# A change to a kernel

A Trainium2 kernel in raw Bass. Each change is traced through the code before it is run; then its result is given, and at the end why.

## The inputs

From the reference program:

~~~python
D_MODEL = 1024
BATCH = 1
SEQ = 512
DEPTH = 2
HEAD_DIM = 64
N_A_LAYERS = DEPTH // 2
N_B_LAYERS = DEPTH - N_A_LAYERS
MEM_LEN = 256
MEM_HEADS = 4
MEM_W = MEM_HEADS * HEAD_DIM
CONV_W = D_MODEL - MEM_W
CONV_K = 31
NSA_HEADS = (D_MODEL - MEM_W) // HEAD_DIM
NSA_W = NSA_HEADS * HEAD_DIM
NSA_KV_GROUPS = 2
HEADS_PER_GROUP = NSA_HEADS // NSA_KV_GROUPS
CMP_L = 32
CMP_STRIDE = 16
CMP_HID = 256
SEL_L = 64
N_SEL = 16
WIN = 512
Q_BLOCK = 128
D_FF = 4 * D_MODEL
KV_W = 6 * NSA_KV_GROUPS * HEAD_DIM
A_IN_W = 2 * CONV_W + MEM_W
B_IN_W = NSA_W + MEM_W + 3 * NSA_HEADS
DEPTH_2 = 1
RWKV_HEADS = 8
RWKV_WIDTH = RWKV_HEADS * HEAD_DIM
ATT_Q_HEADS = 8
ATT_KV_HEADS = 2
ATT_GROUP = ATT_Q_HEADS // ATT_KV_HEADS
ATT_WIDTH = ATT_Q_HEADS * HEAD_DIM
KV_WIDTH = ATT_KV_HEADS * HEAD_DIM
WINDOW = 128
BLOCK = 128
DECAY_LORA = 32
ICLR_LORA = 32
GATE_LORA = 96
D_FF_2 = 2816
N_BRANCH = 2
RMS_EPS = 1e-6
GN_EPS = 64e-5
ATT_COLS = ATT_WIDTH + 2 * KV_WIDTH
DEPTH_3 = 1
CHUNK = 64
def setup_inputs(seed=0):
    out = dict(first_inputs(seed))
    for name, value in second_inputs(seed + 1).items():
        if name != "x":
            out[name + "_2"] = value
    for name, value in third_inputs(seed + 2).items():
        if name != "x":
            out[name + "_3"] = value
    return out
def setup_inputs(seed=0):
    import zlib
    import numpy as np
    out = dict(_drawn_inputs(seed))
    spreads = {}
    factors = {'b_gate_b': 8.0, 'cmp_pe_k': 3.62, 'b_ada_3': 4.495, 'ssm_d_3': 5.839, 'b_glu_3': 6.192}
    for name, (base, spread) in spreads.items():
        noise = np.random.default_rng([zlib.crc32(name.encode()), seed]).standard_normal(out[name].shape)
        drawn = base * np.exp(spread * noise) if base else spread * noise
        out[name] = __import__('jax').numpy.asarray(drawn.astype(out[name].dtype))
    for name, factor in factors.items():
        out[name] = (out[name] * factor).astype(out[name].dtype)
    return out
~~~

## The kernel

This version passes the check below. Parts that the changes do not touch are left out, as marked.

~~~python
from contextlib import ExitStack
from typing import Callable, NamedTuple
import numpy as np
import concourse.bass as bass
from concourse import mybir
F = mybir.dt.float32
R = mybir.dt.float32r
I32 = mybir.dt.int32
ALU = mybir.AluOpType
ACT = mybir.ActivationFunctionType
AX = mybir.AxisListType
MUL, ADD, SUB, MAX, MIN = ALU.mult, ALU.add, ALU.subtract, ALU.max, ALU.min
class Clock:
# ... lines 14 to 17 left out
    def up(self, *name):
        self.n += self.by
        if name:
            self.mark(*name)
        return self.sem, self.by
# ... lines 23 to 26 left out
    def at(self, *name):
        return self.sem, (self.of.get(name, 0) if Clock.draft else self.of[name])
# ... lines 29 to 32 left out
class Ring:
    def __init__(self, tiles, former=None, at=0):
        self.former, self.at = former, at
        self.tiles, self.keys, self.n, self.given, self.slot = tiles, [], 0, {}, {}
    def take(self, *key):
# ... lines 38 to 43 left out
        free = (None, 0) if i < m else self.given.get(self.keys[i - m], (None, 0))
# ... lines 45 to 48 left out
    def last(self, m):
        return [self.given.get(key, (None, 0)) for key in self.keys[self.n - m:self.n]]
    def room(self, *key):
        i, m = (0 if Clock.draft else self.keys.index(key)), len(self.tiles)
        return self.given.get(self.keys[i - m], (None, 0)) if i >= m else (None, 0)
    def last_of(self, tile):
        i = self.n - 1 - (self.n - 1 - tile) % len(self.tiles)
        return self.given.get(self.keys[i], (None, 0))
    def of(self, *key):
        return self.slot.get(key, self.tiles[0]) if Clock.draft else self.slot[key]
    def give(self, clock, *key):
        up = clock.up(*key)
# ... lines 61 to 67 left out
    def then_inc(self, sem, by):
        return self
IDLE = Idle()
class Seq:
    def __init__(self, eng):
        self.eng, self.met = eng, {}
    def wait_ge(self, sem, v):
        if v > self.met.get(id(sem), 0):
            self.met[id(sem)] = v
            if self.eng is not None:
                self.eng.wait_ge(sem, v)
# ... lines 79 to 91 left out
    def f(self, out, src, func, bias=None, scale=1.0, accum=None):
        if self.eng is None:
            return IDLE
        kw = {} if accum is None else {"accum_out": accum}
        if bias is not None:
            kw["bias"] = bias
        return self.eng.activation(out, src, func, scale=scale, **kw)
# ... lines 99 to 101 left out
    def ts(self, out, a, s1, op0, s2=None, op1=None):
        if self.eng is None:
            return IDLE
        if op1 is None:
            return self.eng.tensor_scalar(out, a, s1, None, op0)
        return self.eng.tensor_scalar(out, a, s1, s2, op0, op1)
# ... lines 108 to 140 left out
class Net:
    NRAW, NSPL, PIECES = 3, 3, 12
    def __init__(self, nc, ctx, A, out):
# ... lines 144 to 146 left out
        self.P, self.C, self.D, self.G = Clock(sem("pe")), Clock(sem("act")), Clock(sem("dve")), Clock(sem("pool"))
# ... lines 148 to 153 left out
        self.raw = [sb(f"raw{i}", [128, 2048]) for i in range(self.NRAW)]
        self.lent_base = -(-nc.sbuf_base // 32) * 32
        self.whi = [sb(f"whi{i}", [128, 2048], R) for i in range(self.NSPL)]
# ... lines 157 to 172 left out
        self.raw_in = [Clock(sem(f"raw_in{i}"), 16) for i in range(self.NRAW)]
# ... lines 174 to 180 left out
        self.clocks = [self.P, self.C, self.D, self.G, *self.raw_in, *self.x_in, *self.small_in.values(),
# ... lines 182 to 186 left out
        self.split_at, self.pair_at, self.out_at, self.pair_first, self.out_first = {}, {}, {}, {}, {}
# ... lines 188 to 210 left out
    def restart(self):
        for x in (*self.clocks, *self.rings):
            x.restart()
        self.n_load = self.n_split = self.n_piece = self.n_pair = self.n_outs = self.ada_n = self.ada_d = 0
    def load(self, kind, src, kt, nw, after, gain=None):
# ... lines 216 to 219 left out
        return i, self.raw[i % self.NRAW][:, 0:kt * nw].rearrange("p (k n) -> p k n", k=kt)
    def slab(self, W, r0, kt, c0, nw, after=None, gain=None):
# ... lines 222 to 226 left out
        hi, lo = (t[q // 4 % self.NSPL][:, 0:kt * nw].rearrange("p (k n) -> p k n", k=kt) for t in (self.whi, self.wlo))
# ... lines 228 to 232 left out
    def pieces(self, n, align=1):
        while self.n_piece % align:
            self.piece_free[self.n_piece] = self.free_piece(self.n_piece)
# ... lines 236 to 238 left out
    def free_piece(self, q):
        return self.piece_free.get(q - self.PIECES, (None, 0))
    def piece(self, tiles, q):
        t = tiles[q // 4 % self.NSPL][:, 512 * (q % 4):512 * (q % 4) + 512]
        return t.rearrange("p (k n) -> p k n", k=4)
    BLOCKS = "A11", "A12", "S1", "S2", "A22", "S4", "S3"
    OPENS, CLOSES = (0, 1, 2, 4), (1, 4, 5, 6)
    def block_of(self, s, name):
        w = self.raw[self.pair_at[s][0] % self.NRAW][:, :].rearrange("p (k n) -> p k n", k=8)
        at = dict(A11=w[:, 0:4, 0:128], A12=w[:, 4:8, 0:128], A21=w[:, 0:4, 128:256], A22=w[:, 4:8, 128:256])
        four = lambda t: t[:, :].rearrange("p (k n) -> p k n", k=4)
        at.update(S3=at["A21"], S1=four(self.sums_t[0]), S2=four(self.sums_t[1]), S4=four(self.sums_t[2]))
        return at[name]
    def token_block(self, n, k):
        if n in (3, 4, 6):
            i = (3, 4, 6).index(n)
            return self.tok_t["hi"][i][:, k, :], self.tok_t["lo"][i][:, k, :]
        row, c = {0: (k, 0), 1: (4 + k, 0), 2: (k, 256), 5: (4 + k, 256)}[n]
        return self.ah[:, row, c:c + 256], self.al[:, row, c:c + 256]
    def pair_pe(self, e, key, W, c0, after=None, first=False):
        P, C, D = self.P, self.C, self.D
        src = W[0:1024, c0:c0 + 256].rearrange("(k p) n -> p k n", p=128)
        i, _ = self.load("pairs", src, 8, 256, after)
        s, self.n_pair = self.n_pair, self.n_pair + 1
        q = self.pieces(7)
        self.pair_at[s] = i, q
        banks = []
        for n in range(3):
            bank, free = self.ps.take(key, n)
            e.wait_ge(*free)
            banks.append(bank)
        a, c, b, m = banks[0][:, 0:256], banks[0][:, 256:512], banks[1][:, 0:256], banks[2][:, 0:256]
        for n, out in enumerate((b, a, c, b, m, c, b)):
            e.wait_ge(*D.at("low", s, n))
            if first and n in (2, 3, 4, 6):
                e.wait_ge(*D.at(key[0], "tokens", n))
            if n == 3:
                e.wait_ge(*C.at(key, "P1"))
            elif n == 5:
                e.wait_ge(*C.at(key, "P5"))
            elif n == 6:
                e.wait_ge(*C.at(key, "U2"))
            hi, lo = self.piece(self.whi, q + n), self.piece(self.wlo, q + n)
            for k in range(4):
                xh, xl = self.token_block(n, k)
                e.mm(out, hi[:, k, :], xh, k == 0 and n in self.OPENS, False)
                e.mm(out, hi[:, k, :], xl, False, False)
                t = e.mm(out, lo[:, k, :], xh, False, k == 3 and n in self.CLOSES)
            t.then_inc(*P.up(key, "product", n))
            self.piece_free[q + n] = P.now()
    def pair_sums_pool(self, g, s):
        G, D, b = self.G, self.D, lambda name: self.block_of(s, name)
        used = lambda name: D.at("low", s - 1, self.BLOCKS.index(name)) if s else (None, 0)
        g.wait_ge(*used("S1"))
        g.tt(b("S1"), b("A22"), b("A21"), ADD).then_inc(*G.up("sum", s, "S1"))
        g.wait_ge(*G.now())
        g.tt(b("S3"), b("A11"), b("A21"), SUB).then_inc(*G.up("sum", s, "S3"))
        g.wait_ge(*used("S2"))
        g.tt(b("S2"), b("S1"), b("A11"), SUB).then_inc(*G.up("sum", s, "S2"))
        g.wait_ge(*used("S4"))
        g.wait_ge(*G.now())
        g.tt(b("S4"), b("A12"), b("S2"), SUB).then_inc(*G.up("sum", s, "S4"))
    def outs_pe(self, e, name, g, down, kt, n0, T):
        P, u = self.P, g % 2
        src = down[512 * g:512 * g + 128 * kt, 128 * n0:128 * n0 + 256].rearrange("(k p) n -> p k n", p=128)
        i, _ = self.load("outs", src, kt, 256, None)
        o, self.n_outs = self.n_outs, self.n_outs + 1
        q = self.pieces(2)
        self.out_at[o] = i, q
        for j in range(2):
            bank, free = self.ps.take((name, "down", g), n0 + j)
            e.wait_ge(*free)
            e.wait_ge(*self.G.at("out low", o, j))
            hi, lo = self.piece(self.whi, q + j), self.piece(self.wlo, q + j)
            for k in range(kt):
                if n0 + j == 0:
                    e.wait_ge(*self.D.at(name, "h", g, k))
                xh, xl = T["hh"][:, u, k, :], T["hl"][:, u, k, :]
                e.mm(bank[:, :], hi[:, k, :], xh, k == 0, False)
                e.mm(bank[:, :], hi[:, k, :], xl, False, False)
                t = e.mm(bank[:, :], lo[:, k, :], xh, False, k == kt - 1)
            t.then_inc(*P.up((name, "down", g), n0 + j))
            self.piece_free[q + j] = P.now()
    def outs_split_pool(self, g, o):
# ... lines 323 to 335 stand in the diff
            a.wait_ge(*self.free_piece(q + n))
            a.wait_ge(*(self.raw_in[i % self.NRAW].at(i) if name[0] == "A" else self.G.at("sum", s, name)))
            a.f(self.piece(self.whi, q + n), self.block_of(s, name), ACT.Copy).then_inc(*self.C.up("high", s, n))
            yield
    def pair_low_dve(self, d, s):
        i, q = self.pair_at.get(s, (0, 0))
        for n, name in enumerate(self.BLOCKS):
            d.wait_ge(*self.C.at("high", s, n))
            d.tt(self.piece(self.wlo, q + n), self.block_of(s, name), self.piece(self.whi, q + n).bitcast(F),
                 SUB).then_inc(*self.D.up("low", s, n))
            self.raw_free[i] = self.D.now()
            yield
    def pair_parts_act(self, a, key, m1, m2, free1, free2):
        P, C = self.P, self.C
        X, Y, Z = (self.ps.of(key, n) for n in range(3))
        a.wait_ge(*P.at(key, "product", 0))
        a.wait_ge(*free1)
        a.f(m1[:, 0:256], Y[:, 0:256], ACT.Copy).then_inc(*C.up(key, "P1"))
        yield
        a.wait_ge(*P.at(key, "product", 2))
        a.wait_ge(*free2)
        a.f(m2[:, 256:512], X[:, 256:512], ACT.Copy).then_inc(*C.up(key, "P5"))
        yield
        a.wait_ge(*P.at(key, "product", 3))
        a.f(m1[:, 256:512], Y[:, 0:256], ACT.Copy).then_inc(*C.up(key, "U2"))
        yield
        a.wait_ge(*P.at(key, "product", 4))
        a.f(m2[:, 0:256], Z[:, 0:256], ACT.Copy).then_inc(*self.ps.give(C, key, 2))
        C.mark(key, "P4")
        yield
    def pair_first_dve(self, d, key, m1):
        d.wait_ge(*self.C.at(key, "U2"))
        d.wait_ge(*self.P.at(key, "product", 5))
        d.tt(m1[:, :], m1[:, :], self.ps.of(key, 0)[:, :], ADD).then_inc(*self.ps.give(self.D, key, 0))
    def pair_second_dve(self, d, key, m2):
        d.wait_ge(*self.C.at(key, "P4"))
        d.wait_ge(*self.P.at(key, "product", 6))
        m = m2[:, :].rearrange("p (h t) -> p h t", h=2)
        u = self.ps.of(key, 1)[:, 0:256].unsqueeze(1).to_broadcast([128, 2, 256])
        d.tt(m, m, u, ADD).then_inc(*self.ps.give(self.D, key, 1))
    def token_values(self):
        v, w = self.tok_t["v"]
        return v[:, :, 0:256], v[:, :, 256:512], w[:, :, 0:256], w[:, :, 256:512]
    def token_value_act(self, a, name, k, src, shift):
        a.f(self.tok_t["v"][k // 4][:, k % 4, :], src, ACT.Identity, bias=shift).then_inc(*self.C.up(name, "token value", k))
    def token_sums_dve(self, d, name):
        D, (v11, v12, v21, v22) = self.D, self.token_values()
        d.wait_ge(*self.C.at(name, "token value", 7))
        d.tt(v11, v12, v11, SUB).then_inc(*D.up(name, "sum of tokens", 2))
        d.tt(v12, v22, v12, SUB).then_inc(*D.up(name, "sum of tokens", 6))
        d.wait_ge(*D.now())
        d.tt(v22, v22, v11, SUB).then_inc(*D.up(name, "sum of tokens", 3))
        d.wait_ge(*D.now())
        d.tt(v21, v21, v22, SUB).then_inc(*D.up(name, "sum of tokens", 4))
    def token_parts(self, n):
        v11, v12, v21, v22 = self.token_values()
        src = {2: v11, 3: v22, 4: v21, 6: v12}[n]
        if n == 2:
            return src, self.ah[:, 0:4, 256:512], self.al[:, 0:4, 256:512]
        i = (3, 4, 6).index(n)
        return src, self.tok_t["hi"][i][:, :, :], self.tok_t["lo"][i][:, :, :]
    def tokens_high_act(self, a, name, n):
        src, hi, _ = self.token_parts(n)
        a.wait_ge(*self.D.at(name, "sum of tokens", n))
        a.f(hi, src, ACT.Copy).then_inc(*self.C.up(name, "tokens", n))
    def tokens_low_dve(self, d, name, n):
        src, hi, lo = self.token_parts(n)
        d.wait_ge(*self.C.at(name, "tokens", n))
        d.tt(lo, src, hi.bitcast(F), SUB).then_inc(*self.D.up(name, "tokens", n))
    def barrier(self, e, own, name, banks=False):
        own.mark("end", name)
        for other in (self.P, self.C, self.D):
            if other is not own and (banks or own is not self.P):
                e.wait_ge(*other.at("end", name))
    def ended(self, name):
        return lambda: [x.at("end", name) for x in (self.P, self.C, self.D)]
    def sync(self, s):
        for i, (kind, src, kt, nw, after, gain) in enumerate(self.loads):
            slot = i % self.NRAW
            if i >= self.NRAW:
                s.wait_ge(*self.raw_free.get(i - self.NRAW, (None, 0)))
# ... lines 417 to 419 left out
            dst = self.raw[slot][:, 0:kt * nw].rearrange("p (k n) -> p k n", k=kt)
            if i in self.u_before:
                self.load_u(s, self.u_before[i])
            s.dma(dst, src).then_inc(*self.raw_in[slot].up(i))
# ... lines 424 to 427 left out
    def gpsimd(self, g):
        G, j, pair, outs, stick = self.G, 0, 0, 0, True
        for i, (kind, src, kt, nw, after, gain) in enumerate(self.loads):
# ... lines 431 to 433 left out
            if kind not in ("split", "pairs", "outs"):
                continue
            m, slot = kt * nw, i % self.NRAW
            for w in after() if after else ():
                g.wait_ge(*w)
            g.wait_ge(*self.raw_in[slot].at(i))
# ... lines 440 to 443 left out
            if kind == "outs":
                self.outs_split_pool(g, outs)
                self.raw_free[i] = G.now()
                outs += 1
                continue
            q = self.split_at[j]
            raw, hi, lo = self.raw[slot], self.whi[q // 4 % self.NSPL], self.wlo[q // 4 % self.NSPL]
            for p in range(q, q + 4):
                g.wait_ge(*self.free_piece(p))
            if gain:
                for k in range(0, kt, 4):
                    w = raw[:, nw * k:nw * k + 4 * nw].rearrange("p (k n) -> p k n", k=4)
                    g.tt(w, w, gain(k).unsqueeze(2).to_broadcast([128, 4, nw]), MUL).then_inc(*G.up())
                g.wait_ge(*G.now())
            for c in range(0, m, 1024):
                s = slice(c, min(c + 1024, m))
                g.ts(hi[:, s], raw[:, s], 1.0, MUL, 0.0, ADD).then_inc(*G.up())
            g.wait_ge(*G.now())
            for c in range(0, m, 512):
                s = slice(c, min(c + 512, m))
                g.tt(lo[:, s], raw[:, s], hi[:, s].bitcast(F), SUB).then_inc(*G.up())
# ... lines 465 to 505 left out
    def lin_opening(self, e, parts, act, high, low, order=range(8), unread=0):
# ... lines 507 to 515 left out
        for k in order:
            ah, al = act(k)
            e.wait_ge(*high(k))
# ... lines 519 to 587 left out
    def root_act(self, a, name, n, d, eps, after, ring=None):
# ... lines 589 to 612 left out
    def running_sum_pe(self, e, name, after, ring=None):
# ... lines 614 to 617 left out
    def roots_pe(self, e, name, after, by_token, ring=None):
# ... lines 619 to 708 left out
        C = self.C
# ... lines 710 to 808 left out
    def attention_pe(self, e, name, units, T, ready, streams={}, blocks=0, lag=0, rings=None):
        P, (sr, tr) = self.P, rings or (self.ps, self.ps)
        for s in range(len(units) // 2 + 3 + lag):
# ... lines 812 to 817 left out
            if s == 0:
                self.stream(e, banks[0], streams.get(0, 0))
# ... lines 820 to 826 left out
            if 0 <= i < len(units) and units[i].get("tail") and units[i]["o"][6]:
# ... lines 828 to 839 left out
            for i in (2 * s - 4, 2 * s - 3):
                if 0 <= i < len(units):
# ... lines 842 to 844 left out
                    if i % 2 == 0:
                        self.stream(e, bank, streams.get(s, 0))
# ... lines 847 to 857 left out
            for j in range(len(pair[0][1]["v"]) if pair else 0):
                for i, u in pair:
# ... lines 860 to 864 left out
                    if end:
                        t.then_inc(*P.up(name, "v", i))
                        if ends and not u.get("tail"):
# ... lines 868 to 870 left out
    def attention_act(self, a, name, units, T, out, blocks=0, lag=0, rings=None):
        C, (sr, tr) = self.C, rings or (self.ps, self.ps)
        for s in range(len(units) // 2 + 3 + lag):
            pair = [i for i in (2 * s - 2, 2 * s - 1) if 0 <= i < len(units)]
            for i in pair:
# ... lines 876 to 882 left out
                if units[i].get("sink") is not None:
# ... lines 884 to 902 left out
    def attention_dve(self, d, name, units, T, out=None, between=None, blocks=0, lag=0, rings=None):
        D, (sr, tr) = self.D, rings or (self.ps, self.ps)
        for s in range(len(units) // 2 + 3 + lag):
            if between:
                between()
            for i in (2 * s, 2 * s + 1):
                if i < len(units):
# ... lines 910 to 914 left out
                    d.red(nm, sr.of(name, "s", i)[:, 0:u["nk"]], MAX, negate=True).then_inc(
                        *(D.up(name, "max", i) if u.get("sink") is None else D.up()))
                    if u.get("sink") is not None:
# ... lines 918 to 928 left out
            if 0 <= i < len(units):
# ... lines 930 to 932 left out
                if u.get("sink") is not None:
# ... lines 934 to 936 left out
                if u.get("guard"):
# ... lines 938 to 1045 left out
        P, C, D = self.P, self.C, self.D
# ... lines 1047 to 1133 left out
        P, C, D = self.P, self.C, self.D
# ... lines 1135 to 1187 left out
        P, C, D = self.P, self.C, self.D
# ... lines 1189 to 1290 left out
        P, C, D = self.P, self.C, self.D
# ... lines 1292 to 1368 left out
            k = next(centred, -1)
            if k >= 0:
                self.centre_dve(d, "cvmean", self.cv, self.cv, [k])
        self.attention_dve(d, "mem0", self.mem_units(0, self.aqm, 0, 0), self.mem_at, out, between)
        self.root_dve(d, "cvvar", 512)
        d.wait_ge(*D.now())
        for k in range(6):
            d.wait_ge(*C.at("cvvar", "sq", k))
            d.tt(self.cv[:, k, :], self.cv[:, k, :], self.rb[:, :], MUL).then_inc(*D.up("cvvar", "normed", k))
        D.mark("out0", "rb free")
        for j in range(6):
            d.wait_ge(*C.at("silu", j))
            d.tt(self.al[:, j, :], self.sq.of("silu", j)[:, :], self.ah[:, j, :].bitcast(F), SUB).then_inc(
                *self.sq.give(D, "silu", j))
        self.residual_dve(d, "out0", lambda n: 1.0, self.after_conf)
        self.barrier(d, D, "conf")
    def centre_dve(self, d, name, dst, src, tiles):
        for k in tiles:
            d.wait_ge(*self.P.at(name, "sum"))
            d.wait_ge(*self.C.at(name, "sum"))
            d.tt(dst[:, k, :], src[:, k, :], self.rb[:, :], ADD).then_inc(*self.D.up(name, "centred", k))
    def residual_dve(self, d, name, scale, nxt=None, squares=True):
        for n in range(8):
            d.wait_ge(*self.P.at(name, n))
            d.stt(self.x[:, n, :], self.ps.of(name, n)[:, :], scale(n), self.x[:, n, :], MUL, ADD).then_inc(
                *self.ps.give(self.D, name, n))
            self.D.mark(name, "x", n)
            if squares:
                self.tiles_dve(d, name, n, nxt)
    def mlp_groups(self, nt):
        return [list(range(g, min(g + 4, nt))) for g in range(0, nt, 4)]
    def ada_pe(self, e):
        i, self.ada_n = self.ada_n, self.ada_n + 1
        n, part = i // 3, i % 3
        if n >= 12:
            return
        if part < 2:
            src = self.A["w_ada_3"][0][512 * part:512 * part + 512, 512 * n:512 * n + 512]
            self.ada_at[n, part] = self.load("ada", src.rearrange("(k p) n -> p k n", p=128), 4, 512, None)
            return
        bank, free = self.ps.take("ada", n)
        e.wait_ge(*free)
        e.wait_ge(*self.D.at("ada part", n, 1))
        for m in range(4):
            t = e.mm(bank[:, m:m + 1], self.macc[:, 128 * m:128 * m + 128], self.ones[:, 0:1], True, True)
        t.then_inc(*self.P.up("ada", n))
    def ada_dve(self, d):
        D = self.D
        i, self.ada_d = self.ada_d, self.ada_d + 1
        n, part = i // 3, i % 3
        if n >= 12:
            return
        if part < 2:
            r, w = self.ada_at[n, part]
            d.wait_ge(*self.raw_in[r % self.NRAW].at(r))
            d.wait_ge(*self.C.at("mc"))
            if part == 0 and n:
                d.wait_ge(*self.P.at("ada", n - 1))
            for k in range(4):
                kk = 4 * part + k
                d.wait_ge(*D.now())
                if kk == 0:
                    t = d.ts(self.macc[:, :], w[:, k, :], self.mc[:, 0:1], MUL)
                else:
                    t = d.stt(self.macc[:, :], w[:, k, :], self.mc[:, kk:kk + 1], self.macc[:, :], MUL, ADD)
                t.then_inc(*(D.up() if k < 3 else D.up("ada part", n, part)))
            self.raw_free[r] = D.now()
            return
        d.wait_ge(*self.P.at("ada", n))
        d.tt(self.mods[:, 4 * n:4 * n + 4], self.ps.of("ada", n)[:, 0:4], self.p("b_ada", 4 * n, 4), ADD).then_inc(
            *self.ps.give(D, "ada", n))
    def mlp_pe(self, e, name, gate, up, down, nt, T, ada, between=None, opening=None, last=None, pairs=None):
        normed = lambda k: self.D.at(f"n{name}", k)
        groups = self.mlp_groups(nt)
        def paired(g):
            tiles, n = groups[g], 0
            for p0 in range(0, len(tiles), 2):
                for kind, W in (("gate", gate), ("value", up)):
                    self.pair_first.setdefault(name, self.n_pair)
                    self.pair_pe(e, (name, kind, g, p0), W[0], W[1] + 128 * tiles[p0], pairs, g == 1 and not p0 and kind == "gate")
# ... lines 1449 to 1454 stand in the diff
            if pairs and g:
                return paired(g)
            for p0 in range(0, len(groups[g]), 2):
                if opening and g == p0 == 0:
                    opening([((name, kind, 0, 0), 0, W[0], [W[1], W[1] + 128])
                             for kind, W in (("gate", gate), ("value", up))])
                    continue
                for kind, W in (("gate", gate), ("value", up)):
                    if W is not None:
                        later = (lambda: [normed(3 if opening else 7)]) if g or (gate and p0) else None
                        cols = [W[1] + 128 * c for c in groups[g][p0:p0 + 2]]
                        self.lin(e, (name, kind, g, p0), W[0], 0, 8, cols, self.xact, normed,
                                 between=None if g or p0 or (gate and kind == "value") else between, after=later,
                                 unread=5 if g == p0 == 0 and name in ("mlp0", "mlp1", "ffn2") and W is (gate or up) else 0)
        def second(g):
            u, end = g % 2, last and g == len(groups) - 1
            self.lin(e, (name, "down", g), down, 512 * g, len(groups[g]), [128 * n for n in range(8)],
                     lambda k: (T["hh"][:, u, k, :], T["hl"][:, u, k, :]),
                     lambda k: self.D.at(name, "h", g, k), False,
                     behind=(lambda n: self.sums_behind_pe(e, last, n)) if end else None)
        for g in range(len(groups) + 1):
            if g < len(groups):
                first(g)
                if g == len(groups) - 1 and not pairs:
                    self.P.mark("used", name)
                if ada:
                    self.ada_pe(e)
            if g and not (pairs and g < len(groups)):
                second(g - 1)
            if g and ada and g < len(groups):
                self.ada_pe(e)
    def relu_act(self, a, name, T, g, p0):
        for i in range(p0, p0 + 2):
            gt = T["gt"][i][:, :]
            a.wait_ge(*self.D.at(name, "relu", g, i))
            if g > 1:
                a.wait_ge(*self.P.at((name, "down", g - 2), 7))
            a.f(T["hh"][:, g % 2, i, :], gt, ACT.Square).then_inc(*self.C.up())
            a.wait_ge(*self.C.now())
            a.f(gt, gt, ACT.Square).then_inc(*self.C.up(name, "hh", g, i))
    def relu_dve(self, d, name, T, g, p0):
        for i in range(p0, p0 + 2):
            key = ((name, "value", g, p0), i - p0)
            d.wait_ge(*self.P.at(*key))
            if g:
                d.wait_ge(*self.D.at(name, "h", g - 1, i))
            d.stt(T["gt"][i][:, :], self.ps.of(*key)[:, :], 0.0, self.rb[:, :], MAX, MUL).then_inc(
                *self.ps.give(self.D, *key))
            self.D.mark(name, "relu", g, i)
        for i in range(p0, p0 + 2):
            d.wait_ge(*self.C.at(name, "hh", g, i))
            d.tt(T["hl"][:, g % 2, i, :], T["gt"][i][:, :], T["hh"][:, g % 2, i, :].bitcast(F), SUB).then_inc(
                *self.D.up(name, "h", g, i))
    def gated_act(self, a, name, T, g, pair, p0, rooted, amid=None):
        P, C, D = self.P, self.C, self.D
        for i in pair:
            key, gt = ((name, "gate", g, p0), i - p0), T["gt"][i][:, :]
            if rooted:
                a.wait_ge(*D.at(name, "rooted", g, i))
                a.f(gt, gt, ACT.Silu).then_inc(*C.up(name, "silu", g, i))
            else:
                a.wait_ge(*P.at(*key))
                if g:
                    a.wait_ge(*D.at(name, "made", g - 1, i))
                a.f(gt, self.ps.of(*key)[:, :], ACT.Silu).then_inc(*self.ps.give(C, *key))
                C.mark(name, "silu", g, i)
        if amid:
            amid()
        for i in pair:
            self.hidden_high_act(a, name, T, g, i)
    def hidden_high_act(self, a, name, T, g, i):
        if g > 1:
            a.wait_ge(*self.P.at((name, "down", g - 2), 7))
        a.wait_ge(*self.D.at(name, "made", g, i))
        a.f(T["hh"][:, g % 2, i, :], self.scr.of(name, "h", g, i)[:, :], ACT.Copy).then_inc(
            *self.C.up(name, "hh", g, i))
    def hidden_low_dve(self, d, name, T, g, i):
        d.wait_ge(*self.C.at(name, "hh", g, i))
        d.tt(T["hl"][:, g % 2, i, :], self.scr.of(name, "h", g, i)[:, :], T["hh"][:, g % 2, i, :].bitcast(F),
             SUB).then_inc(*self.scr.give(self.D, name, "h", g, i))
    def paired_silu_act(self, a, name, T, g, i):
        gt = T["gt"][i][:, :]
        a.wait_ge(*self.D.at(name, "gate", g, i))
# ... lines 1538 to 1549 stand in the diff
            if p0 or g > 1:
                for i in (p0 - 2, p0 - 1) if p0 else (2, 3):
                    self.hidden_high_act(a, name, T, g if p0 else g - 1, i)
            some(parts, 1)
            some(high, 2)
            some(parts, 1)
            some(high, 1)
            some(parts, 1)
            run(high)
            s += 1
            last = not more and p0 + 2 == len(tiles)
            high = iter(()) if last else self.pair_high_act(a, s)
# ... lines 1562 to 1567 stand in the diff
                self.paired_silu_act(a, name, T, g, i)
            some(parts, 1)
            some(high, 2)
            some(parts, 1)
            some(high, 1)
            some(parts, 1)
            run(high)
        if not more:
            for i in pair:
                self.hidden_high_act(a, name, T, g, i)
    def paired_dve(self, d, name, T, g, tiles, more, add):
        C, D, P, some, s = self.C, self.D, self.P, self.some, self.pair_first.get(name, 0) + 4 * (g - 1)
        def adds(g, n0, m):
            for n in range(n0, n0 + m):
                key = ((name, "down", g), n)
                d.wait_ge(*P.at(*key))
                d.wait_ge(*D.at(name, "sum", g - 1, n) if g else (None, 0))
                add(d, n, self.ps.of(*key), self.x[:, n, :]).then_inc(*self.ps.give(D, *key))
                D.mark(name, "sum", g, n)
        m, n = 8 // len(tiles), 0
        for p0 in range(0, len(tiles), 2):
            m1, m2 = T["gt"][p0], T["gt"][p0 + 1]
            s += 1
            low = self.pair_low_dve(d, s)
            if p0:
                adds(g - 1, n, m)
                n += m
            elif g > 1:
                adds(g - 2, 6, 2)
            some(low, 3)
            if p0 or g > 1:
                for i in (p0 - 2, p0 - 1) if p0 else (2, 3):
                    self.hidden_low_dve(d, name, T, g if p0 else g - 1, i)
            some(low, 2)
            self.pair_first_dve(d, (name, "gate", g, p0), m1)
            D.mark(name, "gate", g, p0)
            some(low, 1)
            self.pair_second_dve(d, (name, "gate", g, p0), m2)
            D.mark(name, "gate", g, p0 + 1)
            run(low)
            s += 1
            last = not more and p0 + 2 == len(tiles)
            low = iter(()) if last else self.pair_low_dve(d, s)
            up = [self.scr.take(name, "h", g, i)[0] for i in (p0, p0 + 1)]
            adds(g - 1, n, m)
            n += m
            some(low, 4)
            self.pair_first_dve(d, (name, "value", g, p0), up[0])
            some(low, 1)
            d.wait_ge(*C.at(name, "silu", g, p0))
            d.wait_ge(*D.now())
            d.tt(up[0][:, :], m1[:, :], up[0][:, :], MUL).then_inc(*D.up(name, "made", g, p0))
            self.pair_second_dve(d, (name, "value", g, p0), up[1])
            d.wait_ge(*C.at(name, "silu", g, p0 + 1))
            d.wait_ge(*D.now())
            d.tt(up[1][:, :], m2[:, :], up[1][:, :], MUL).then_inc(*D.up(name, "made", g, p0 + 1))
            run(low)
        if not more:
            for i in (p0, p0 + 1):
                adds(g - 1, n, 1)
                n += 1
                self.hidden_low_dve(d, name, T, g, i)
            adds(g - 1, n, 8 - n)
    def gated_dve(self, d, name, T, g, pair, p0, rooted, amid=None):
        P, C, D = self.P, self.C, self.D
        if rooted:
            for i in pair:
                key = ((name, "gate", g, p0), i - p0)
                d.wait_ge(*P.at(*key))
                if g:
                    d.wait_ge(*D.at(name, "made", g - 1, i))
                d.tt(T["gt"][i][:, :], self.ps.of(*key)[:, :], self.rb[:, :], MUL).then_inc(*self.ps.give(D, *key))
                D.mark(name, "rooted", g, i)
        for i in pair:
            s, free = self.scr.take(name, "h", g, i)
            key = ((name, "value", g, p0), i - p0)
            d.wait_ge(*free)
            d.wait_ge(*P.at(*key))
            d.wait_ge(*C.at(name, "silu", g, i))
            d.tt(s[:, :], T["gt"][i][:, :], self.ps.of(*key)[:, :], MUL).then_inc(*self.ps.give(D, *key))
            if rooted:
                d.wait_ge(*D.now())
                d.tt(s[:, :], s[:, :], self.rb[:, :], MUL).then_inc(*D.up())
            D.mark(name, "made", g, i)
        if amid:
            amid()
        for i in pair:
            self.hidden_low_dve(d, name, T, g, i)
    def mlp_act(self, a, name, gated, nt, T, rooted, squares, nxt, extra=None, pairs=False):
        groups = self.mlp_groups(nt)
        for g in range(len(groups)):
# ... lines 1659 to 1663 left out
            if pairs:
# ... lines 1665 to 1667 left out
                high = self.pair_high_act(a, self.pair_first.get(name, 0))
                self.some(high, 4)
                def amid():
                    a.wait_ge(*self.P.at((name, "value", 0, 2), 1))
                    self.tokens_high_act(a, name, 2)
                    run(high)
# ... lines 1674 to 1683 left out
        C = self.C
# ... lines 1685 to 1700 left out
        C, D = self.C, self.D
# ... lines 1702 to 1723 left out
    def mlp_dve(self, d, name, gated, nt, T, add, rooted, squares, ada, nxt, turns=None, amid=None, pairs=False):
        P, C, D = self.P, self.C, self.D
        groups = self.mlp_groups(nt)
        for g in range(len(groups) + 1):
# ... lines 1728 to 1730 left out
            if pairs and g == 0:
                self.gated_dve(d, name, T, 0, (0, 1), 0, rooted)
                self.token_sums_dve(d, name)
                low = self.pair_low_dve(d, self.pair_first.get(name, 0))
# ... lines 1735 to 1806 left out
    def hidden_pe(self, e, name, v, W1):
# ... lines 1808 to 1812 left out
        for k0 in (0, 8):
            src = W1[128 * k0:128 * k0 + 1024, 0:256].rearrange("(k p) n -> p k n", p=128)
            r, w = self.load("whole", src, 8, 256, None)
            e.wait_ge(*self.raw_in[r % self.NRAW].at(r))
# ... lines 1817 to 1824 left out
        P, C, T = self.P, self.C, self.cmp_t
# ... lines 1826 to 1857 left out
        C, kb = self.C, self.cmp_t["kb"]
# ... lines 1859 to 1869 left out
        P, C, D = self.P, self.C, self.D
# ... lines 1871 to 1876 left out
        P, C = self.P, self.C
# ... lines 1878 to 1898 left out
        C, D, T = self.C, self.D, self.cmp_t
# ... lines 1900 to 1930 left out
    def gained_dve(self, d, c0):
        i = self.query_load.get(c0, 0)
        d.wait_ge(*self.raw_in[i % self.NRAW].at(i))
        for k in range(8):
            w = self.raw[i % self.NRAW][:, 256 * k:256 * k + 256]
# ... lines 1936 to 1938 left out
        P, C, D, A = self.P, self.C, self.D, self.A
# ... lines 1940 to 1988 left out
        P, C, D, A, T = self.P, self.C, self.D, self.A, self.cmp_t
# ... lines 1990 to 2051 left out
        P, C, D = self.P, self.C, self.D
# ... lines 2053 to 2108 left out
        at = self.act_tiles(dict(**{f"p{i}": [512] for i in range(self.NP)},
                                 **{f"pt{i}": [512] for i in range(self.NT)}, st=[self.NSM, 4, 2]))
# ... lines 2111 to 2118 left out
        for tiles in order:
# ... lines 2120 to 2141 left out
    def ffn2_act(self, a, name, nxt):
# ... lines 2143 to 2145 left out
        self.mlp_act(a, name, True, 22, self.mlp1_t[0], True, name == "ffn1", nxt,
                     (lambda g: {2: self.ssm_sines_act, 3: self.ssm_cosines_act}.get(g, lambda a: None)(a))
# ... lines 2148 to 2176 left out
        units, kT, at = [], self.swa_k, self.m2["at"]
# ... lines 2178 to 2189 left out
        P, C, D, A, m = self.P, self.C, self.D, self.A, self.m2
# ... lines 2191 to 2230 left out
        P, C, D, A, m = self.P, self.C, self.D, self.A, self.m2
# ... lines 2232 to 2289 left out
        P, C, D, m = self.P, self.C, self.D, self.m2
# ... lines 2291 to 2342 left out
    def load_constants(self):
        at, rwc = self.load("const", self.A["rwc"].rearrange("p (k n) -> p k n", k=1), 1, NRWC, None)
        self.rwc_at, self.rwc = at, rwc[:, 0, :]
        self.wl_at, self.wl = self.load("const", self.A["lora"].rearrange("p (k n) -> p k n", k=2), 2, 512, None)
        d1 = self.raw[self.wl_at % self.NRAW][:, 1024:2048].rearrange("p (a b) -> p a b", b=64)
        self.wkv_t["D"] = [self.wkv_t["D"][0], d1]
    def constants(self, e):
        e.wait_ge(*self.raw_in[self.rwc_at % self.NRAW].at(self.rwc_at))
    def factors(self, e):
        e.wait_ge(*self.raw_in[self.wl_at % self.NRAW].at(self.wl_at))
# ... lines 2353 to 2382 left out
    def high_of_branch_act(self, a, name, T, br, src, tiles=range(4)):
        for k in tiles:
            a.f(T["hi"][br][:, k, :], src[:, k, :], ACT.Copy).then_inc(*self.C.up(name, "hi part", br, k))
    def low_of_branch_dve(self, d, name, T, br, src, tiles=range(4)):
# ... lines 2387 to 2395 left out
    def merge_pe(self, e, name, T, Ws, after, between=None):
# ... lines 2397 to 2515 left out
        at = lambda o, n, m: self.macc[:, o:o + n * m].rearrange("p (a b) -> p a b", b=m)
# ... lines 2517 to 2621 left out
        D, C, T = self.D, self.C, self.fin
# ... lines 2623 to 2708 left out
        D, C, T = self.D, self.C, self.ln1
# ... lines 2710 to 2797 left out
        D, C, T = self.D, self.C, self.ln2
# ... lines 2799 to 2817 left out
        P, C, D, A, m = self.P, self.C, self.D, self.A, self.m3
# ... lines 2819 to 2850 left out
        P, C, D, A, m = self.P, self.C, self.D, self.A, self.m3
# ... lines 2852 to 2896 left out
        P, C, D, m = self.P, self.C, self.D, self.m3
# ... lines 2898 to 2939 left out
        P, C, D, T, m = self.P, self.C, self.D, self.st_t, self.m3
# ... lines 2941 to 2982 left out
        P, C, D, T, m = self.P, self.C, self.D, self.st_t, self.m3
# ... lines 2984 to 3022 left out
        P, C, D, T = self.P, self.C, self.D, self.st_t
# ... lines 3024 to 3052 left out
    def stick_pool(self, g):
        P, C, D, G, T = self.P, self.C, self.D, self.G, self.st_t
# ... lines 3055 to 3169 left out
        C, D, m, tmp, step = self.C, self.D, self.m3, self.setup_tmp, self.step
# ... lines 3171 to 3283 left out
        P, C, D, t, out = self.P, self.C, self.D, self.tab_t, self.tab_out
# ... lines 3285 to 3293 left out
        P, C, D, t, out = self.P, self.C, self.D, self.tab_t, self.tab_out
# ... lines 3295 to 3331 left out
    def ssm_pe(self, e, s):
        P, C, D = self.P, self.C, self.D
# ... lines 3334 to 3345 left out
        if j is not None:
# ... lines 3347 to 3349 left out
            XT = self.raw[at % self.NRAW][:, :].rearrange("p (q b r n) -> p q b r n", q=4, b=2, r=2)
# ... lines 3351 to 3353 left out
            e.wait_ge(*self.raw_in[at % self.NRAW].at(at))
# ... lines 3355 to 3362 left out
        if j is not None:
            at, U4 = {i: table(j, i) for i in (1, 2)}, self.U4[j]
            TM = self.raw[at[1] % self.NRAW][:, :].rearrange("p (q b n) -> p q b n", q=4, b=2)
            WC = self.raw[at[2] % self.NRAW][:, :].rearrange("p (r q n) -> p r q n", r=2, q=4)
            b, free = self.st_m.take("ssm", j, "y")
            e.wait_ge(*free)
            for i in (1, 2):
                e.wait_ge(*self.raw_in[at[i] % self.NRAW].at(at[i]))
# ... lines 3371 to 3384 left out
        P, C = self.P, self.C
# ... lines 3386 to 3495 left out
        self.P, self.C, self.D = net.P, net.C, net.D
# ... lines 3497 to 3501 left out
        e, net, P, C, D, T, m = self.e, self.net, self.P, self.C, self.D, self.T, self.net.m2
# ... lines 3503 to 3548 left out
        tiles = dict(AR=T["AR"][q], BK=T["BK"])
# ... lines 3550 to 3564 left out
        e, net, P, C, D, T = self.e, self.net, self.P, self.C, self.D, self.T
# ... lines 3566 to 3589 left out
        e, net, P, C, D, T, v = self.e, self.net, self.P, self.C, self.D, self.T, self.net.m2["v"]
# ... lines 3591 to 3621 left out
        e, net, P, C, D, T = self.e, self.net, self.P, self.C, self.D, self.T
# ... lines 3623 to 3648 left out
        e, net, P, C, D, T = self.e, self.net, self.P, self.C, self.D, self.T
# ... lines 3650 to 3723 left out
        self.P, self.C, self.D = net.P, net.C, net.D
# ... lines 3725 to 3728 left out
        a, net, C, D, P, T = self.a, self.net, self.C, self.D, self.P, self.T
# ... lines 3730 to 3746 left out
        a, net, C, T, t = self.a, self.net, self.C, self.T, self.net.tok(q)
# ... lines 3748 to 3757 left out
        a, net, C, P, T = self.a, self.net, self.C, self.P, self.T
# ... lines 3759 to 3767 left out
        a, net, C, T = self.a, self.net, self.C, self.T
# ... lines 3769 to 3774 left out
        a, net, C, T = self.a, self.net, self.C, self.T
# ... lines 3776 to 3786 left out
        a, net, C, T = self.a, self.net, self.C, self.T
# ... lines 3788 to 3798 left out
        a, net, C, D = self.a, self.net, self.C, self.D
# ... lines 3800 to 3823 left out
        self.P, self.C, self.D = net.P, net.C, net.D
# ... lines 3825 to 3830 left out
        d, net, C, D, T, m, t = self.d, self.net, self.C, self.D, self.T, self.net.m2, self.net.tok(q)
# ... lines 3832 to 3850 left out
        d, net, C, D, T, t = self.d, self.net, self.C, self.D, self.T, self.net.tok(q)
# ... lines 3852 to 3867 left out
        d, C, D, P, T = self.d, self.C, self.D, self.P, self.T
# ... lines 3869 to 3887 left out
        d, net, C, D, T, m, t = self.d, self.net, self.C, self.D, self.T, self.net.m2, self.net.tok(q)
# ... lines 3889 to 3909 left out
        d, net, C, D, P, T = self.d, self.net, self.C, self.D, self.P, self.T
# ... lines 3911 to 3933 left out
        d, net, C, D, P, T = self.d, self.net, self.C, self.D, self.P, self.T
# ... lines 3935 to 3992 left out
        d, net, C, D, P, T, m = self.d, self.net, self.C, self.D, self.P, self.T, self.net.m2
# ... lines 3994 to 4028 left out
        at = slice(128 * p, 128 * p + 128)
# ... lines 4030 to 4072 left out
    at, o = {}, 0
    for n, w in items:
        at[n] = (o, w)
# ... lines 4076 to 4197 left out
~~~

## The check

Each version is built for the chip and then run in the instruction-level simulator with its race detector on. The run must end, and the outputs must be finite and agree with the reference within bounds. A version can fail by a data race, a semaphore race, a deadlock, NaN or inf, wrong values, a read of memory that it has not written, or a refusal by the build. The simulator fills memory that was never written with NaN and refuses most reads of bytes that still belong to an earlier tile.

## Change 1, to the kernel above

~~~diff
--- before.py
+++ after.py
@@ -323,13 +323,17 @@
         i, q = self.out_at[o]
         raw = self.raw[i % self.NRAW][:, 0:1024].rearrange("p (k n) -> p k n", k=4)
         for j in range(2):
-            g.wait_ge(*self.free_piece(q + j))
-            g.ts(self.piece(self.whi, q + j), raw[:, :, 128 * j:128 * j + 128], 1.0, MUL, 0.0, ADD).then_inc(
-                *self.G.up("out high", o, j))
-        for j in range(2):
-            g.wait_ge(*self.G.at("out high", o, j))
+            g.wait_ge(*self.C.at("out high", o, j))
             g.tt(self.piece(self.wlo, q + j), raw[:, :, 128 * j:128 * j + 128], self.piece(self.whi, q + j).bitcast(F),
                  SUB).then_inc(*self.G.up("out low", o, j))
+    def outs_high_act(self, a, o):
+        i, q = self.out_at.get(o, (0, 0))
+        raw = self.raw[i % self.NRAW][:, 0:1024].rearrange("p (k n) -> p k n", k=4)
+        a.wait_ge(*self.raw_in[i % self.NRAW].at(i))
+        for j in range(2):
+            a.wait_ge(*self.free_piece(q + j))
+            a.f(self.piece(self.whi, q + j), raw[:, :, 128 * j:128 * j + 128], ACT.Copy).then_inc(
+                *self.C.up("out high", o, j))
     def pair_high_act(self, a, s):
         i, q = self.pair_at.get(s, (0, 0))
         for n, name in enumerate(self.BLOCKS):
@@ -1449,6 +1453,7 @@
                     if g == len(groups) - 1 and p0 + 2 == len(tiles) and kind == "value":
                         self.P.mark("used", name)
                     for n in range(n, n + 8 // len(tiles), 2):
+                        self.out_first.setdefault(name, self.n_outs)
                         self.outs_pe(e, name, g - 1, down, len(groups[g - 1]), n, T)
                     n += 2
         def first(g):
@@ -1538,12 +1543,18 @@
         a.f(gt, gt, ACT.Silu).then_inc(*self.C.up(name, "silu", g, i))
     def paired_act(self, a, name, T, g, tiles, more):
         D, some, s = self.D, self.some, self.pair_first.get(name, 0) + 4 * (g - 1)
+        o = self.out_first.get(name, 0) + 4 * (g - 1)
+        def outs(o):
+            for o in range(o, o + 4 // len(tiles)):
+                self.outs_high_act(a, o)
+            return o + 1
         for p0 in range(0, len(tiles), 2):
             pair = (p0, p0 + 1)
             s += 1
             high = self.pair_high_act(a, s)
             parts = self.pair_parts_act(a, (name, "gate", g, p0), *(T["gt"][i] for i in pair),
                                         *(D.at(name, "made", g - 1, i) for i in pair))
+            o = outs(o)
             some(high, 1)
             some(parts, 1)
             some(high, 2)
@@ -1562,6 +1573,7 @@
             keys = [(name, "h", g, i) for i in pair]
             parts = self.pair_parts_act(a, (name, "value", g, p0), *(self.scr.of(*k) for k in keys),
                                         *(self.scr.room(*k) for k in keys))
+            o = outs(o)
             some(high, 2)
             some(parts, 1)
             for i in pair:
~~~

### Trace

1. Hunks in order.
 - `outs_split_pool`: the `ts` into whi, its `free_piece` wait and the "out high" tick on G go; the Pool now waits `self.C.at("out high", o, j)`.
 - New `outs_high_act`: ScalarE waits `raw_in` and `free_piece`, copies raw into the whi piece and ticks C.
 - `mlp_pe`: `out_first.setdefault(name, self.n_outs)`.
 - `paired_act`: start index `o` and helper `outs`.
 - Two calls `o = outs(o)`, one per gate step and one per value step.

2. Do the indices agree between engines? PE with 4 tiles: `range(n, n + 8 // len(tiles), 2)` is `range(n, n+2, 2)`, one `outs_pe` per kind, so 4 per group (n = 0, 2, 4, 6). With 2 tiles: `range(n, n+4, 2)`, two per kind, again 4. ScalarE makes `4 // len(tiles)` = 1 or 2 per step, and returns the last index plus 1. For 22 tiles the groups are 4,4,4,4,4,2. Group g starts at first + 4(g-1): group 1 takes 0..3, group 3 takes 8..11, group 5 takes 16,17 then 18,19. Every "out high" that the Pool waits for is produced once, under the same key.

3. Are the names there? `out_first` stands in the constructor's line beside `pair_first`; `out_at.get(o, (0, 0))` and `out_first.get(name, 0)` survive a draft as the pair lookups do. `restart` zeroes `n_outs`, so the recorded first index repeats in the next pass. `Clock.at` yields 0 in a draft for a name not yet recorded, and the recorded mark later. The order in which engines are emitted is left out; the "high" marks rely on it in the same form.

4. Operands: raw is an fp32 SBUF tile, viewed `[128, 4, 128]`; the whi piece is `[128, 4, 128]` float32r. ScalarE reads and writes SBUF, and `pair_high_act` already makes this conversion with `ACT.Copy`. `kt` is 4 for the down slabs streamed here, because only the final group has 2 tiles and that one goes through `second`. All 1024 raw columns read are therefore loaded. The low part is raw minus whatever whi holds, so the pair still sums to raw.

5. Is the raw slot protected from reload? `gpsimd` sets `self.raw_free[i] = G.now()` after the two subtractions. Each subtraction waits C's tick for its half, and that tick comes on completion of the ScalarE read. Sync's reload waits G, hence also follows ScalarE's read and its `raw_in` wait, so the later DMA increment on that semaphore is ordered behind the wait.

6. The Pool no longer waits `free_piece` before writing wlo. Does a PE read of the old low piece remain unordered? ScalarE waits P's tick for piece q+j-12, then writes whi and ticks C; the Pool waits that C tick. The chain P → C → G covers the matmuls that read the old hi and lo. PE waits "out low" on G, which follows C, so whi is also complete before the matmul. The Pool's subtraction reads whi before its G tick, and PE's use follows that tick, so a later overwriter waiting P is behind it as well.

7. Can ScalarE's new in-order waits make a cycle? With 4 tiles a step uses 7+2 = 9 pieces. Call the pair base 9t: outs pieces 9t+7 and 9t+8 wait pieces 9t-5 and 9t-4, which are products 4 and 5 of pair t-1. When `outs(o)` is reached, all parts of pair t-1 (P1, P5, U2, P4) and all highs of pair t are issued on ScalarE, so PE's products 4 and 5 of t-1 need nothing later from ScalarE. Before them stands outs t-2, whose high was issued earlier.
 Load of outs t is index 2t+1 and reuses the slot of 2t-2, pair t-1, freed by its last DVE low, issued a step before. The Pool meets outs t before pair t+1's sums; ScalarE issues outs t before the first high of t+1. The orders match.

8. First trip, g=1, t=0: outs pieces look back to pieces of group 0's slabs, whose products do not depend on this call; the printed `amid` already waits the last value product there. The slots looked back to are group 0 loads (an ada load could shift the count, and DVE frees that without later ScalarE work).

9. The two-tile last group: 7+4 = 11 pieces per step. Gate step after a 9-piece step: the four outs pieces wait previous base +4, +5, +6, +7, the last being the outs for columns 6 of down g-2. That one has `n0 + j` of 6, so no "h" wait, and its operands come from a group long finished. Does it need the deferred `hidden_high_act` for tiles 2,3, which ScalarE issues after `outs`? No, that belongs to g-1.
 Value step: the pieces wait previous +6, product 6 of the gate pair, and +7 to +9, outs of the gate step for down g-1 columns 0 to 2. These wait "h" of g-1 for k = 0..3; tiles 2 and 3 got their highs in the gate step, under `if p0 or g > 1`, and the lows in DVE's gate step. Their banks are freed by DVE's gate step or `adds(g-1, ...)`, which waits only P. Raw slots: L+4 and L+5 reuse L+1 and L+2, freed by the Pool after highs already issued. No cycle.

10. With `g == 1` and p0 = 0, hidden highs are skipped; their absence leaves the new calls untouched. For the `last` step `high` is empty, yet `outs(o)` is still called, so the Pool's wait is met. No block was dropped with a wait that another access relied on, beyond the one in step 6.

11. Weighing: the riskiest new access is the Pool's wlo write without its own piece wait, closed by `g.wait_ge(*self.C.at("out high", o, j))` behind ScalarE's `free_piece` wait. The second risk is a hang from ScalarE's blocking waits, and the counts of steps 7 to 9 close it. The left-out piece alignment and emission order leave a small doubt. The forecast is that the version passes.

Verdict before the run: it passes the check (chance of passing: 88 in 100).

### Result

The version passed the check. It also gave the right result on a Trainium2 chip.

## Why change 1 passed

A near version deadlocked:

~~~text
DeadlockException: Deadlock detected!
simulate(): machine quiescent with 44 timeline(s) still parked — deadlock:
  core 0 I-16736: parked on SemWait { wait: SyncWait { sync_type: semaphore, id: 101, ant_name: Some("act"), wait_mode: sem_ge_imm, wait_value: Some(1370), wait_reg: None }, receive_overhead_ns: 29 }
  core 0 I-21844: parked on SemWait { wait: SyncWait { sync_type: semaphore, id: 103, ant_name: Some("pool"), wait_mode: sem_ge_imm, wait_value: Some(1384), wait_reg: None }, receive_overhead_ns: 8 }
~~~

From that version to this one:

~~~diff
--- before.py
+++ after.py
@@ -1555,4 +1555,5 @@
             parts = self.pair_parts_act(a, (name, "gate", g, p0), *(T["gt"][i] for i in pair),
                                         *(D.at(name, "made", g - 1, i) for i in pair))
+            o = outs(o)
             some(high, 1)
             some(parts, 1)
@@ -1567,5 +1568,4 @@
             some(parts, 1)
             run(high)
-            o = outs(o)
             s += 1
             last = not more and p0 + 2 == len(tiles)
@@ -1574,4 +1574,5 @@
             parts = self.pair_parts_act(a, (name, "value", g, p0), *(self.scr.of(*k) for k in keys),
                                         *(self.scr.room(*k) for k in keys))
+            o = outs(o)
             some(high, 2)
             some(parts, 1)
@@ -1584,5 +1585,4 @@
             some(parts, 1)
             run(high)
-            o = outs(o)
         if not more:
             for i in pair:
~~~

The weak place is the order in which ScalarE and the Pool meet their blocking waits. On PE, `pair_pe` for pair t is followed by `outs_pe` t and then pair t+1, so the Pool walks its loads as sums t, outs t, sums t+1. In `outs_split_pool` the Pool now blocks on `g.wait_ge(*self.C.at("out high", o, j))`.

ScalarE, in the step of pair t, issues the highs of pair t+1. The third of these, S1, waits `self.G.at("sum", s, name)`. The line `o = outs(o)` before `some(high, 1)` (and before `some(high, 2)` in the value step) puts "out high" t ahead of that wait, so both engines take outs t before sums t+1.

The near version called `outs(o)` after `run(high)`. ScalarE then waited for sums t+1, which the Pool issues after outs t, while the Pool waited for an "out high" that stood behind ScalarE's wait. The message fits: one instruction is parked on "act" at 1370 and another on "pool" at 1384. The second is likely ScalarE's wait; the message does not name engines. By the code the cycle closes already in the first paired step.

The rule comes from the code: each engine's waits block in program order. The message confirms the deadlock.

The trace in hindsight. Step 7 decided it: "The Pool meets outs t before pair t+1's sums; ScalarE issues outs t before the first high of t+1" is exactly the order that the near version broke.

One detail in step 7 is false, without effect: the last low of pair t-1 is "issued a step before". `paired_dve` issues the lows of pair s+1 in the step of s, so those of t-1 fall in step t-2, two before step t.

Step 9 is loose, also without effect, where it says that `adds` "waits only P" and that DVE frees the banks: `adds` also waits DVE's own earlier "sum" tick, and each pair's third bank is freed by ScalarE's P4.

The recounts of 9 and 11 pieces per step, the look-back of 12 and the three raw slots hold. Step 2's 22 tiles stand in the printed call of `mlp_act` in `ffn2_act`; that the paired call has as many, step 3's emission order and step 8's group 0 loads rest on left-out lines; the pass shows that no hang arose from them.

To carry over. When a Pool split is handed to ScalarE, list both engines' blocking waits in program order: the ScalarE copy for one load must stand before any ScalarE wait on Pool work that the Pool issues after that load.
